# A change to a kernel

A Trainium2 kernel in Tile. Each change is traced through the code before it is run; then its result is given, and at the end why.

## The inputs

From the reference program:

~~~python
D_MODEL = 1024
BATCH = 1
SEQ = 2048
DEPTH = 2
DEC_BATCH = 1
DEC_SEQ = 32
PAST_LEN = 4096
CHUNK = 64
N_A_LAYERS = DEPTH // 2
N_B_LAYERS = DEPTH - N_A_LAYERS
A_HEADS = 8
A_DK = 128
A_DV = 128
A_QK = A_HEADS * A_DK
A_VW = A_HEADS * A_DV
CONV_W = 4
CONV_DIM = 2 * A_QK + A_VW
A_IN = CONV_DIM + A_VW + 2 * A_HEADS
B_Q_HEADS = 16
B_KV_HEADS = 4
B_GROUP = B_Q_HEADS // B_KV_HEADS
B_HD = 64
B_QW = B_Q_HEADS * B_HD
B_KVW = B_KV_HEADS * B_HD
B_IN = 2 * B_QW
WINDOW = 128
WINDOW_CHUNKS = WINDOW // CHUNK
ROPE_DIMS = B_HD // 4
ROPE_THETA = 500000.0
DN_ALPHA = (2 * DEPTH) ** 0.25
DN_BETA = (8 * DEPTH) ** -0.25
LN_EPS = 1e-5
RMS_EPS = 1e-6
kernel_name = 'yoco_gdn_swa_sink_stream_step'
_drawn_inputs = setup_inputs
def setup_inputs(seed: int = 0) -> dict:
    key = jax.random.key(seed)
    ks = jax.random.split(key, 24)
    def nrm(k, shape, scale):
        return jax.random.normal(k, shape, jnp.float32) * scale
    cache_rows = min(WINDOW, PAST_LEN)
    dt = jnp.exp(jax.random.uniform(ks[9], (N_A_LAYERS, A_HEADS), jnp.float32,
                                    minval=math.log(1e-3), maxval=math.log(1e-1)))
    return {
        'x_prompt': nrm(ks[0], (BATCH, SEQ, D_MODEL), 1.0),
        'x_sample': nrm(ks[1], (DEC_BATCH, DEC_SEQ, D_MODEL), 1.0),
        'state_delta': nrm(ks[2], (N_A_LAYERS, DEC_BATCH, A_HEADS, A_DK, A_DV), A_DK ** -0.5),
        'state_conv': nrm(ks[3], (N_A_LAYERS, DEC_BATCH, CONV_W - 1, CONV_DIM), 1.0),
        'cache_k': nrm(ks[4], (DEC_BATCH, cache_rows, B_KV_HEADS, B_HD), 1.0),
        'cache_v': nrm(ks[5], (DEC_BATCH, cache_rows, B_KV_HEADS, B_HD), 1.0),
        'a_w_in': nrm(ks[6], (N_A_LAYERS, D_MODEL, A_IN), D_MODEL ** -0.5),
        'a_conv_w': nrm(ks[7], (N_A_LAYERS, CONV_W, CONV_DIM), CONV_W ** -0.5),
        'a_log': jnp.log(jax.random.uniform(ks[8], (N_A_LAYERS, A_HEADS), jnp.float32, minval=1.0, maxval=16.0)),
        'a_dt_bias': dt + jnp.log(-jnp.expm1(-dt)),
        'a_norm_w': 1.0 + nrm(ks[10], (N_A_LAYERS, A_DV), 0.02),
        'a_w_out': nrm(ks[11], (N_A_LAYERS, A_VW, D_MODEL), (A_VW ** -0.5) * DN_BETA),
        'a_ln_g': 1.0 + nrm(ks[12], (N_A_LAYERS, D_MODEL), 0.02),
        'a_ln_b': nrm(ks[13], (N_A_LAYERS, D_MODEL), 0.02),
        'b_w_kv': nrm(ks[14], (D_MODEL, 2 * B_KVW), D_MODEL ** -0.5),
        'b_w_in': nrm(ks[15], (N_B_LAYERS, D_MODEL, B_IN), D_MODEL ** -0.5),
        'b_sinks': nrm(ks[16], (N_B_LAYERS, B_Q_HEADS), 0.5),
        'b_w_out': nrm(ks[17], (N_B_LAYERS, B_QW, D_MODEL), (B_QW ** -0.5) * DN_BETA),
        'b_ln_g': 1.0 + nrm(ks[18], (N_B_LAYERS, D_MODEL), 0.02),
        'b_ln_b': nrm(ks[19], (N_B_LAYERS, D_MODEL), 0.02),
    }
def setup_inputs(seed=0):
    import zlib
    import numpy as np
    out = dict(_drawn_inputs(seed))
    spreads = {}
    factors = {'a_norm_w': 8.0,
     'a_ln_g': 2.879,
     'a_ln_b': 2.677,
     'b_sinks': 64.0,
     'b_ln_g': 8.416,
     'b_ln_b': 8.252}
    for name, (base, spread) in spreads.items():
        noise = np.random.default_rng([zlib.crc32(name.encode()), seed]).standard_normal(out[name].shape)
        drawn = base * np.exp(spread * noise) if base else spread * noise
        out[name] = __import__('jax').numpy.asarray(drawn.astype(out[name].dtype))
    for name, factor in factors.items():
        out[name] = (out[name] * factor).astype(out[name].dtype)
    return out
~~~

## The kernel

This version passes the check below. Parts that the changes do not touch are left out, as marked.

~~~python
import itertools
import math
import types
from contextlib import ExitStack
import numpy as np
import concourse.bass as bass
import concourse.tile as tile
from concourse import mybir
F32 = mybir.dt.float32
F32R = mybir.dt.float32r
I32 = mybir.dt.int32
AF = mybir.ActivationFunctionType
ALU = mybir.AluOpType
AX = mybir.AxisListType
PSUM = bass.MemoryType.PSUM
# ... lines 16 to 21 left out
TB = 416
NB = NT // TB
KC = D // 128
# ... lines 25 to 30 left out
def new_pool(tc, es, name, bufs=1, space=None, side=None):
    kw = {"reuse_waits": "tile"}
    if side is not None:
        kw["side"] = side
    if space is not None:
        kw["space"] = space
    return es.enter_context(tc.tile_pool(name=name, bufs=bufs, **kw))
def fetch_weights(nc, pool, src):
    raw = pool.tile([128, KC, 128], F32, tag="w_raw", name="w_raw", bufs=1)
# ... lines 40 to 45 left out
    sub.tensor_tensor(out=lo[:], in0=raw[:], in1=hi[:], op=ALU.subtract)
# ... lines 47 to 52 left out
    for s, raw in raws:
        nc.scalar.copy(h[:, s, :], raw)
        sub.tensor_tensor(out=l[:, s, :], in0=raw, in1=h[:, s, :], op=ALU.subtract)
# ... lines 56 to 69 left out
def drain(gen):
    for _ in gen:
        pass
class P1:
    FREE = 15
    def __init__(self, tc, left, right, mid, I, O, T, G):
        self.tc, self.nc, self.I, self.O, self.T, self.G = tc, tc.nc, I, O, T, G
# ... lines 77 to 82 left out
        self.one = one = new_pool(tc, mid, "p1_one", 1, side="right")
# ... lines 84 to 91 left out
        raw = one.tile([128, KC, 16], F32, tag="th", name="wab_raw")
# ... lines 93 to 117 left out
        return (self.ppl if self.turn % 3 == 0 else self.ppr).tile([128, 512], F32, tag="ps", name="ps")
    def qkv(self):
        nc, I, T, G, big, one = self.nc, self.I, self.T, self.G, self.big, self.one
# ... lines 121 to 167 left out
        nc, T, one = self.nc, self.T, self.one
# ... lines 169 to 198 left out
    def ordered(self, R, parts):
        nc, I = self.nc, self.I
        w = split_weights(nc, self.wp, I["w_in"][self.FREE + 1], nc.gpsimd)
        raw = fetch_weights(nc, self.wp, I["w_in"][self.FREE + 2])
        matrices = None
        for i in range(self.FREE + 1, 24):
# ... lines 205 to 208 left out
            for b in range(NB):
# ... lines 210 to 215 left out
                if i == self.FREE + 2 and b == 1:
                    drain(last)
# ... lines 218 to 220 left out
            last = c
            R, w = nxt, following
        self.room = self.one, ("parts", "gtmp")
# ... lines 224 to 226 left out
    def decays(self):
        nc, G, T = self.nc, self.G, self.T
# ... lines 229 to 232 left out
        def load(m):
            t, q = todo[m]
            n, hs = min(128, NT - t * 128), slice(q * 4, q * 4 + 4)
            if m % 2:
                E = both[:, m // 2 % 2]
            else:
                E = self.one.tile([128, 4, 128], F32, tag=("parts", "sel")[m // 2 % 2], name="E")
            nc.sync.dma_start(E[:, :, :n], T["gcum"][t, hs, :n].partition_broadcast(128))
            return E, t, n, hs
        ahead = [load(0), load(1), load(2)]
# ... lines 243 to 260 left out
        ps = self.ps()
# ... lines 262 to 299 left out
    def subtract(self):
# ... lines 301 to 305 left out
        raw = self.fetched
# ... lines 307 to 318 left out
        return self.ppl.tile([128, 512], F32, tag="ps", name="ps")
def gates(nc, I, T, G, abT, gtmp, one, pt):
    V = nc.vector
# ... lines 322 to 329 left out
    V.tensor_tensor(out=x, in0=abT[:, :, 0:8], in1=bcast(dtb), op=ALU.add)
    V.scalar_tensor_tensor(out=e, in0=x, scalar=-1.0, in1=x, op0=ALU.mult, op1=ALU.min)
    nc.scalar.activation(e, e, AF.Exp)
    V.tensor_scalar(out=s, in0=e, scalar1=2.0, scalar2=None, op0=ALU.add)
    V.reciprocal(out=s, in_=s)
    V.tensor_tensor(out=s, in0=s, in1=e, op=ALU.mult)
    V.tensor_tensor(out=w, in0=s, in1=s, op=ALU.mult)
    V.tensor_scalar(out=r, in0=w, scalar1=1.0 / 15.0, scalar2=None, op0=ALU.mult)
    for c in (13, 11, 9, 7, 5, 3):
        V.scalar_tensor_tensor(out=r, in0=r, scalar=1.0 / c, in1=w, op0=ALU.add, op1=ALU.mult)
    V.tensor_scalar(out=r, in0=r, scalar1=1.0, scalar2=2.0, op0=ALU.add, op1=ALU.mult)
    V.tensor_tensor(out=r, in0=r, in1=s, op=ALU.mult)
    V.scalar_tensor_tensor(out=r, in0=x, scalar=0.0, in1=r, op0=ALU.max, op1=ALU.add)
    V.scalar_tensor_tensor(out=r, in0=r, scalar=-1.0, in1=bcast(al), op0=ALU.mult, op1=ALU.mult)
    nc.gpsimd.memset(G["ekd"][:, NTT - 1, :], 0.0)
    nc.scalar.activation(w, abT[:, :, 8:16], AF.Exp, scale=-1.0)
    V.tensor_scalar(out=w, in0=w, scalar1=1.0, scalar2=None, op0=ALU.add)
    V.reciprocal(out=G["cc"], in_=w)
    ps = pt.tile([128, 512], F32, tag="tp", name="g_ps")
# ... lines 349 to 361 left out
    V.tensor_tensor(out=gl, in0=gl, in1=gc, op=ALU.subtract)
    nc.scalar.activation(G["ekd"][:, 0:NTT - 1, :], gl[:, 0:NTT - 1, :], AF.Exp)
    nc.scalar.activation(G["ekd"][:32, NTT - 1, :], gl[:32, NTT - 1, :], AF.Exp)
    V.tensor_scalar(out=G["ngc"][:], in0=gc, scalar1=-1.0, scalar2=None, op0=ALU.mult)
# ... lines 366 to 375 left out
    V = nc.vector
# ... lines 377 to 379 left out
    V.tensor_scalar(out=ei, in0=xi, scalar1=23, scalar2=None, op0=ALU.logical_shift_right)
    V.tensor_scalar(out=mi, in0=xi, scalar1=0x7FFFFF, scalar2=0x3F800000, op0=ALU.bitwise_and, op1=ALU.bitwise_or)
    V.tensor_copy(s[:], ei)
    V.tensor_scalar(out=e[:], in0=s[:], scalar1=-127.0, scalar2=math.log(2.0), op0=ALU.add, op1=ALU.mult)
    V.tensor_tensor(out=out, in0=out, in1=e[:], op=ALU.add)
    V.tensor_scalar(out=s[:], in0=m[:], scalar1=1.0, scalar2=None, op0=ALU.add)
    V.reciprocal(out=s[:], in_=s[:])
    V.scalar_tensor_tensor(out=s[:], in0=m[:], scalar=-1.0, in1=s[:], op0=ALU.add, op1=ALU.mult)
    V.tensor_tensor(out=m[:], in0=s[:], in1=s[:], op=ALU.mult)
    V.tensor_scalar(out=r[:], in0=m[:], scalar1=1.0 / 15.0, scalar2=None, op0=ALU.mult)
    for c in (13, 11, 9, 7, 5, 3):
        V.scalar_tensor_tensor(out=r[:], in0=r[:], scalar=1.0 / c, in1=m[:], op0=ALU.add, op1=ALU.mult)
    V.tensor_scalar(out=r[:], in0=r[:], scalar1=1.0, scalar2=2.0, op0=ALU.add, op1=ALU.mult)
    V.tensor_tensor(out=r[:], in0=r[:], in1=s[:], op=ALU.mult)
    V.tensor_tensor(out=out, in0=out, in1=r[:], op=ALU.add)
def norms(nc, G, parts, sel, kind, one, pt):
    V = nc.vector
    ps = pt.tile([128, 512], F32, tag="tp", name="n_ps")
# ... lines 398 to 403 left out
    V.tensor_scalar(out=x[:].rearrange("p (t h) -> p t h", h=H), in0=pv.rearrange("p h t -> p t h"),
                    scalar1=4e-6, scalar2=None, op0=ALU.add)
    xv = x[:].rearrange("p (t h) -> p t h", h=H)
    if kind == 0:
        V.tensor_scalar(out=G["eq"][:], in0=xv, scalar1=128.0 * RMS_EPS, scalar2=None, op0=ALU.mult)
# ... lines 409 to 411 left out
    V.scalar_tensor_tensor(out=G["hn"][:], in0=xv, scalar=0.5, in1=rv, op0=ALU.mult, op1=ALU.mult)
    V.reciprocal(out=x[:], in_=x[:])
    V.tensor_tensor(out=G["cc"], in0=G["cc"], in1=xv, op=ALU.mult)
    V.tensor_tensor(out=G["ekd"][:], in0=G["ekd"][:], in1=G["cc"], op=ALU.mult)
    add_log(nc, G["ngc"][:].rearrange("p t h -> p (t h)"), G["cc"].rearrange("p t h -> p (t h)"), one, 128, w)
def newton_steps(nc, pool, x, y, n, w, tag):
    V = nc.vector
    t = pool.tile([128, w], F32, tag=tag + "_t", name=tag + "_t")
    V.tensor_scalar(out=y[:n].bitcast(I32), in0=x[:n].bitcast(I32), scalar1=1, scalar2=None,
                    op0=ALU.logical_shift_right)
    yield
    V.tensor_scalar(out=y[:n].bitcast(I32), in0=y[:n].bitcast(I32), scalar1=-1, scalar2=0x5F3759DF,
                    op0=ALU.mult, op1=ALU.add)
    yield
    for _ in range(3):
        V.scalar_tensor_tensor(out=t[:n], in0=x[:n], scalar=-0.5, in1=y[:n], op0=ALU.mult, op1=ALU.mult)
        yield
        V.tensor_tensor(out=t[:n], in0=t[:n], in1=y[:n], op=ALU.mult)
        yield
        V.scalar_tensor_tensor(out=y[:n], in0=t[:n], scalar=1.5, in1=y[:n], op0=ALU.add, op1=ALU.mult)
        yield
def newton_column(nc, pool, x, y, n, tag):
    V = nc.vector
    t = pool.tile([128, 1], F32, tag=tag + "_t", name=tag + "_t")
    h = pool.tile([128, 1], F32, tag=tag + "_h", name=tag + "_h")
    V.tensor_scalar(out=y[:n].bitcast(I32), in0=x[:n].bitcast(I32), scalar1=1, scalar2=None,
                    op0=ALU.logical_shift_right)
    yield
    V.tensor_scalar(out=y[:n].bitcast(I32), in0=y[:n].bitcast(I32), scalar1=-1, scalar2=0x5F3759DF,
                    op0=ALU.mult, op1=ALU.add)
    yield
    V.tensor_scalar(out=h[:n], in0=x[:n], scalar1=-0.5, scalar2=None, op0=ALU.mult)
    yield
    for _ in range(3):
        V.tensor_scalar(out=t[:n], in0=h[:n], scalar1=y[:n, 0:1], scalar2=y[:n, 0:1], op0=ALU.mult, op1=ALU.mult)
# ... lines 447 to 456 left out
class LateGate:
# ... lines 458 to 460 left out
    def multiply(self, m):
# ... lines 462 to 469 left out
        if self.unit % 4 == 0:
            drain(self.gen)
# ... lines 472 to 490 left out
    def subtract(self, m):
# ... lines 492 to 497 left out
    STEPS = {"GA0": multiply, "GA1": multiply, "GA2": multiply, "GA3": multiply, "gth": tanh, "gz1": weigh, "gz2": keep,
             "WH": cast, "WL": subtract}
    def plan(self, order, first, whole):
        self.todo = [(name, m) for m in range(16)
                     for name in ("WH", "WL", "GA0", "GA1", "GA2", "GA3", "gth", "gz1", "gz2")]
        self.whole, self.shift = whole, whole - first - dict(order)["GA3"]
# ... lines 504 to 526 left out
"""
# ... lines 528 to 558 left out
    def load(self, ch, name, halves=(0, 1)):
        nc, T, n, ti = self.nc, self.T, ch.n, ch.ti
        own = ch.pool is not None and name not in "zE"
        w = n if own else 128
        if name in ("gb", "k"):
            if own:
                t = ch.pool.tile([128, 8, w], F32, tag="c" + name, name=name, bufs=1)
            else:
                t = self.four.tile([128, 8, w], F32, tag=name, name=name, bufs=1 if name == "gb" else self.BUFS)
            ch.__dict__[name] = t
            src = T["grow"][ti, :, :n].partition_broadcast(128) if name == "gb" else T["k"][ti, :, :, :n]
            nc.sync.dma_start(t[:, :, :n], src)
        elif name == "E":
            ch.E = self.two.tile([128, 8, 128], F32, tag="E", name="E")
            nc.sync.dma_start(ch.E[:n, :, :n], T["E"][ti, :n, :, :n])
        else:
            for q in halves:
                if own:
                    t = ch.pool.tile([128, 4, w], F32, tag=f"c{name}{q}", name=name, bufs=1)[:]
                elif name == "q":
                    t = self.four.tile([128, 4, w], F32, tag="q", name="q", bufs=5)[:]
                else:
                    t = self.sml.tile([128, 4, w], F32, tag="vz", name=name, bufs=3)[:]
                ch.__dict__.setdefault(name, {})[q] = t
                nc.sync.dma_start(t[:, :, :n], T[name][ti, :, q * 4:q * 4 + 4, :n])
# ... lines 584 to 613 left out
    def chain(self, ch, P, a, z, tag):
        n, L, Tt = ch.n, ch.L, ch.Tt
        k, tm = ch.tm if tag is None else (a // 8 * 8, None)
        if tm is None:
            tm = self.sml.tile([128, 32 - k, 8], F32, tag=tag, name="tm")
            ch.tm = k, tm
        for j in range(a, z):
            i0, w = j + 1, j // 4 + 1
            sh = [n, 31 - j, w]
            P.tensor_tensor(out=tm[:n, i0 - k:, :w], in0=L[:n, i0:, j:j + 1].to_broadcast(sh),
                            in1=Tt[:n, j:j + 1, :w].to_broadcast(sh), op=ALU.mult)
            P.tensor_tensor(out=Tt[:n, i0:, :w], in0=Tt[:n, i0:, :w], in1=tm[:n, i0 - k:, :w], op=ALU.subtract)
            yield
    def early(self, ch, j):
        cut = [ch.split * i // 6 for i in range(7)]
        drain(self.chain(ch, self.nc.gpsimd, cut[j], cut[j + 1], "tm" if j == 0 else None))
    def late(self, ch, j):
        cut = [ch.split + (31 - ch.split) * i // 3 for i in range(4)]
        drain(self.chain(ch, self.nc.vector, cut[j], cut[j + 1], "ta" if j == 0 else None))
# ... lines 633 to 742 left out
    def output(self, ch, q):
        n, op = ch.n, ch.__dict__.pop(f"op{q}")
        if "o" not in ch.__dict__:
            ch.o = self.two.tile([128, 8, 128], F32, tag="o", name="o", bufs=1)
            ch.X = self.two.tile([128, 8], F32, tag="Xo", name="Xo")
# ... lines 748 to 764 left out
    def mean(self, ch):
        n, X = ch.n, ch.X
        self.nc.vector.scalar_tensor_tensor(out=X[:n], in0=X[:n], scalar=1.0 / 128, in1=self.G["eq"][:n, ch.ti, :],
                                            op0=ALU.mult, op1=ALU.add)
    def root(self, ch):
        ch.r = self.two.tile([128, 8], F32, tag="ro_y", name="ro_y")
        drain(newton_steps(self.nc, self.sml, ch.X, ch.r, ch.n, 8, "ro"))
# ... lines 772 to 787 left out
    def steps(self):
# ... lines 789 to 799 left out
        for q in range(2):
            two = {"G": self.blocks, "N": self.weighted, "gq": self.pairs, "at": self.inside, "ks": self.recall,
# ... lines 802 to 827 left out
    def run(self, chunks, S, gate, second, side, done):
        order = [(t[:t.index("+")], int(t[t.index("+") + 1:])) for t in self.ORDER.split()]
        steps, last = self.steps(), len(chunks) - 1
# ... lines 831 to 957 left out
class OutNorm:
# ... lines 959 to 982 left out
    def tile(self, parts, r, n, tail=False):
        nc, V = self.nc, self.nc.vector
        ghi, glo = parts
        st = self.two.tile([128, 2, 6], F32, tag="st", name="st")
        w = self.w
        for c in range(2):
            cs = slice(c * 512, c * 512 + 512)
            ps = self.pp.tile([128, 512], F32, tag="po", name="po")
            for k in range(KC):
                out_products(nc, ps, ghi, glo, (w[0][:, k, cs], w[1][:, k, cs]), k, n)
                if k % 2 == 1:
                    yield (4 if n <= 64 else 6) * 0.227
            add_products(nc, r, glo, ps, cs, n)
            V.bn_stats(out=st[:n, c, :], in_=r[:n, cs])
        mv = self.two.tile([128, 2], F32, tag="mv", name="mv")
        V.bn_aggr(out=mv[:n], in_=st[:n])
        ve = self.two.tile([128, 1], F32, tag="ve", name="ve")
        V.tensor_scalar(out=ve[:n], in0=mv[:n, 1:2], scalar1=LN_EPS, scalar2=None, op0=ALU.add)
        rs = self.two.tile([128, 1], F32, tag="ln_y", name="ln_y")
        drain(newton_column(nc, self.two, ve, rs, n, "ln"))
        tabs = self.tabs
        if not tail:
            nb = self.two.tile([128, 1], F32, tag="nb", name="nb")
            V.scalar_tensor_tensor(out=nb[:n], in0=mv[:n, 0:1], scalar=-1.0, in1=rs[:n], op0=ALU.mult, op1=ALU.mult)
            nc.scalar.activation(r[:n], r[:n], AF.Identity, bias=nb[:n, 0:1], scale=rs[:n, 0:1])
            nc.gpsimd.tensor_tensor(out=r[:n], in0=r[:n], in1=tabs[0][:n], op=ALU.mult)
            nc.gpsimd.tensor_tensor(out=r[:n], in0=r[:n], in1=tabs[1][:n], op=ALU.add)
        else:
            for c in range(2):
                cs = slice(c * 512, c * 512 + 512)
                V.scalar_tensor_tensor(out=r[:n, cs], in0=r[:n, cs], scalar=mv[:n, 0:1], in1=tabs[0][:n, cs],
                                       op0=ALU.subtract, op1=ALU.mult)
                V.scalar_tensor_tensor(out=r[:n, cs], in0=r[:n, cs], scalar=rs[:n, 0:1], in1=tabs[1][:n, cs],
                                       op0=ALU.mult, op1=ALU.add)
        yield r
class O1:
    def __init__(self, tc, es, I, O, T, G):
# ... lines 1020 to 1023 left out
        self.room = lambda: self.on.one.tile([128, KC, 128], F32, tag="g", name="hT")
# ... lines 1025 to 1028 left out
    def turned(self, h, c0, row, n):
        nc, T = self.nc, self.T
        hT = self.room()
        for q in range(2):
# ... lines 1033 to 1037 left out
            copy(hT[:, q * 4:q * 4 + 4, :n], tr[:, :, :n])
            if q == 1:
                nc.sync.dma_start(T["hT"][:, :, c0:c0 + n].rearrange("h p t -> p h t"), hT[:, :, :n])
            yield 0.44
    def tiles(self, tiles, ready, more):
        late = iter(())
# ... lines 1044 to 1048 left out
        for i, t in enumerate(tiles):
# ... lines 1050 to 1053 left out
            ahead = self.fetch(*tiles[i + 1]) if i + 1 < len(tiles) else None
            following = self.rows(*tiles[i + 1]) if i + 1 < len(tiles) else None
            self.on.queue = self.nc.sync
            for j, out in enumerate(self.on.tile(got, r, t[2], True)):
                if isinstance(out, float):
                    yield out
                    if j == 3 and ahead is not None:
                        ahead = self.on.split(ahead, tiles[i + 1][2])
                    if j >= 6:
                        yield from itertools.islice(late, 1)
            self.nc.sync.dma_start(self.T["h"][t[1]:t[1] + t[2], :], out[:t[2]])
            late = self.turned(out, *t)
            got, r = ahead, following
            if i + 2 == len(tiles):
                yield from more(1)
        yield from more(2)
# ... lines 1070 to 1076 stand in the diff
        self.res0 = new_pool(tc, right, "p2_res0", 1, side="right")
        self.wk = new_pool(tc, right, "p2_wk", 9, side="right")
        self.ring = [new_pool(tc, right, "p2_wa", 1, side="right")]
# ... lines 1080 to 1086 stand in the diff
        self.sub = self.nc.gpsimd
    def open_left(self, left):
# ... lines 1089 to 1094 stand in the diff
    def raw_act(self, k, b):
        t = self.wk.tile([128, TB], F32, tag="o", name="act_raw")
        self.nc.sync.dma_start(t[:], self.T["hT"][k, :, b * TB:(b + 1) * TB])
        return t
    def load0(self):
        h, l = (self.res0.tile([128, KC, TB], F32R, tag=t, name=t) for t in ("act_hi", "act_lo"))
        self.x0 = h, l
        for k in range(KC):
            t = self.raw_act(k, 0)
            self.part(t[:], h[:, k, :], l[:, k, :], self.nc.gpsimd)
    def part(self, raw, hi, lo, sub):
        self.nc.scalar.copy(hi, raw)
        sub.tensor_tensor(out=lo, in0=raw, in1=hi, op=ALU.subtract)
    def operand(self, raw):
# ... lines 1109 to 1111 left out
        self.part(raw, hi[:], lo[:], self.sub)
# ... lines 1113 to 1120 left out
        yield self.operand(raw[:, 4:8])
    def sevens(self, raws):
        r1, r2 = raws
        a, b = slice(0, 4), slice(4, 8)
# ... lines 1125 to 1131 stand in the diff
        yield self.operand(s1[:])
        P.tensor_tensor(out=r2[:, a], in0=r1[:, a], in1=r2[:, a], op=ALU.subtract)
        yield self.operand(r2[:, a])
        yield self.operand(r2[:, b])
# ... lines 1136 to 1167 stand in the diff
        def fetch():
            s.raw = self.fetch(i)
        def prep():
            s.gen = s.gen or self.halves(s.raw)
            return next(s.gen)
        def rhs(half):
            ks = slice(half * 4, half * 4 + 4)
            return self.x0[0][:, ks], self.x0[1][:, ks]
        def bank(half):
            if half == 0:
                s.ps = new_ps()
            return s.ps[:, :TB]
        def after():
            c = self.out()
            self.nc.scalar.activation(c[:], s.ps[:, :TB], AF.Copy, scale=self.scale(i))
            self.finish(c, i, 0)
        new = types.SimpleNamespace
        return [new(fetch=fetch, prep=prep, rhs=lambda: rhs(0), ps=lambda: bank(0), start=True, stop=False, after=None, paired=False),
                new(fetch=None, prep=prep, rhs=lambda: rhs(1), ps=lambda: bank(1), start=False, stop=True, after=after, paired=False)]
    def group(self, i, c, d):
        nc, V, f = self.nc, self.nc.vector, self.scale(i)
        s = types.SimpleNamespace(raw=None, gen=None, o={})
        def fetch():
            s.raw = self.fetch(i), self.fetch(i + 1)
        def prep():
            s.gen = s.gen or self.sevens(s.raw)
            return next(s.gen)
# ... lines 1195 to 1201 stand in the diff
        def copied(name, key):
            t = s.o[key] = self.out()
            nc.scalar.activation(t[:], s.o[name][:, :TB], AF.Copy, scale=f)
            return t
        def added(name, key):
            t = s.o.pop(key)
            V.scalar_tensor_tensor(out=t[:], in0=s.o[name][:, :TB], scalar=f, in1=t[:], op0=ALU.mult, op1=ALU.add)
            return t
        def after7():
            copied("X", "u3")
            self.finish(added("Z", "u3"), i + 1, d)
        steps = {"P1": ("b11", "X", True, lambda: copied("X", "p1")),
                 "P2": ("b21", "Y", True, lambda: self.finish(added("Y", "p1"), i, c)),
                 "P6": ("t2", "X", False, lambda: copied("X", "u2")),
                 "P5": ("t1", "Z", True, None),
                 "P7": ("t3", "X", False, after7),
                 "P4": ("t4", "X", False, lambda: self.finish(copied("X", "c"), i + 1, c)),
                 "P3": ("b22", "Z", False, lambda: self.finish(added("Z", "u2"), i, d))}
        out = {}
        for n, (act, b, start, after) in steps.items():
            out[n] = types.SimpleNamespace(fetch=fetch if n == "P1" else None, prep=prep, rhs=lambda act=act: self.x[act],
                                           ps=bank(b), start=start, stop=True, after=after, paired=True)
        return out
    def groups(self, tiles, c, d):
        out, last = [], None
        for i in tiles:
            g = self.group(i, c, d)
            if last:
                out += [g["P1"], last["P4"], g["P2"], last["P3"]]
# ... lines 1231 to 1233 left out
            last = g
        return out, last["P4"], last["P3"]
    def plan(self, first, late_ps):
        def singles(tiles, ps):
            return [p for i in tiles for p in self.single(i, ps)]
        tiles = range(0, 20, 2)
# ... lines 1240 to 1261 stand in the diff
            yield next(self.main)
    def ps(self):
        return self.ppr.tile([128, 512], F32, tag="ps", name="ps")
    def stream(self, products):
        look, ahead = self.LOOK, self.LOOK + self.FETCH
        n = len(products)
        for m in range(n + ahead):
            j = m - self.FETCH
# ... lines 1270 to 1273 left out
            p = m - ahead
            if p < 0:
                continue
            if products[p].paired:
                drain(self.side)
                next(self.beside, None)
            yield from self.multiply(products[p])
            if products[p].after:
                products[p].after()
            for _ in range(self.STEPS):
                next(self.side, None)
            self.settle(self.now)
            self.now += 1
            yield 1.13
    kept, turns = False, 0
    now, later, side, beside = 0, (), iter(()), iter(())
    def settle(self, until):
        due, self.later = ([x for x in self.later if (x[0] <= until) == d] for d in (True, False))
        for _, f in due:
            f()
    def delay(self, f, n=None):
        self.later = [*self.later, (self.now + (n or self.DELAY), f)]
    def out_weights(self):
        nc, I, T, w = self.nc, self.I, self.T, D // 2
        for k in range(KC):
# ... lines 1299 to 1308 stand in the diff
        ps = p.ps()
        for k in range(4):
            nc.tensor.matmul(ps, hi[:, k, :], xh[:, k, :], start=p.start and k == 0, stop=False, skip_group_check=True)
# ... lines 1312 to 1315 left out
    def scale(self, i):
        return 1.0 if i < self.Q else 0.125 if i < self.Z else 0.5
    def finish(self, c, i, b):
        nc, T, ts = self.nc, self.T, slice(b * TB, b * TB + TB)
# ... lines 1320 to 1324 left out
        elif i < self.Q:
            self.delay(lambda: self.turn(c, i - self.V, b))
        elif i < self.Z:
# ... lines 1328 to 1332 left out
        else:
            t = self.out()
            nc.scalar.activation(t[:], c[:], AF.Tanh)
            nc.vector.scalar_tensor_tensor(out=c[:], in0=t[:], scalar=1.0, in1=c[:], op0=ALU.add, op1=ALU.mult)
            self.delay(lambda: nc.sync.dma_start(T["bz"][i - self.Z, :, ts], c[:]))
    def regroup(self, c, j, ts, dst):
        nc, row = self.nc, self.T["rows"][j]
        self.delay(lambda: nc.sync.dma_start(row[:, ts], c[:]))
        n = 128 // len(dst)
        for m, d in enumerate(dst):
            src = row[m * n:m * n + n, ts].rearrange("(g r) n -> g r n", r=16)
            self.delay(lambda d=d, src=src: nc.sync.dma_start(d, src), self.DELAY + 4)
    def rope(self, a, n, b):
        nc, V = self.nc, self.nc.vector
        cs = self.tab.tile([128, 2, TB], F32, tag="cs", name="cs")
        nc.sync.dma_start(cs[:], self.I["cs"][b])
        s = self.out()
# ... lines 1350 to 1362 stand in the diff
class Attention:
    EARLY = 3
    LATE = 5
    def __init__(self, tc, left, I, O, T, G):
        self.tc, self.nc, self.I, self.O, self.T, self.G = tc, tc.nc, I, O, T, G
        nc, V = tc.nc, tc.nc.vector
        L = "left"
        self.one = one = new_pool(tc, left, "t_one", 1, side=L)
        self.two = new_pool(tc, left, "t_two", 3, side=L)
        self.thr = new_pool(tc, left, "t_thr", 4, side=L)
        self.first = new_pool(tc, left, "t_wo", 1, side=L)
        self.ps_s = new_pool(tc, left, "t_ps", 1, PSUM, side=L)
        self.ps_t = new_pool(tc, left, "t_pt", 2, PSUM, side=L)
# ... lines 1376 to 1388 stand in the diff
        self.pend = []
        self.data = {}
    def weights(self, pool, a, z):
        w = pool.tile([128, 2, z - a, D], F32R, tag="wo", name="wo")
        self.w += [w[:, :, k] for k in range(z - a)]
        for k in range(a, z):
            self.nc.sync.dma_start(w[:, :, k - a].bitcast(F32), self.T["wob"][:, k].rearrange("a p d -> p a d"))
            yield
    def early_weights(self):
        return self.weights(self.first, 0, self.EARLY)
    def middle_weights(self, left):
        return self.weights(new_pool(self.tc, left, "t_wo2", 1, side="left"), self.EARLY, self.LATE)
    def open_right(self, right):
        tc, I = self.tc, self.I
        R = "right"
        self.oone = new_pool(tc, right, "u_one", 1, side=R)
        self.otwo = new_pool(tc, right, "u_two", 2, side=R)
# ... lines 1406 to 1412 left out
    def load_values(self, a, z):
        src = self.T["bv"][0:NP, :].rearrange("(c k) (h x) -> k c h x", k=64, h=2)
# ... lines 1415 to 1417 left out
    def next_bank(self):
        self.turns += 1
        return self.out_bank(self.turns % 2)
    def out_bank(self, i):
        return self.ps_o.tile([128, 512], F32, tag=("oa", "ob")[i], name="ot")
    def place_sinks(self, p, units, n, sinks):
        if self.held.get(p) != (n, sinks):
            self.held[p] = n, sinks
            src = self.sinks[:, sinks:sinks + 2 * units].rearrange("r (h u) t -> r h u t", h=2)
            self.nc.scalar.copy(self.S[p][:, :, :units, n - 1:n + 1], src)
    def open_softmax(self, S):
        x = types.SimpleNamespace(S=S, n=S.shape[3])
        x.e = self.thr.tile([128, 2, S.shape[2], 193], F32, tag="e", name="e", bufs=2)
        x.P = self.thr.tile([128, 2, 384], F32, tag="P", name="P", bufs=3)
# ... lines 1432 to 1517 left out
    def sampled_keys(self):
        nc, I, T, one, two = self.nc, self.I, self.T, self.one, self.two
# ... lines 1520 to 1531 left out
    def sampled_scores(self, p):
        nc = self.nc
        ks, _, _, qs, _ = self.sampled
# ... lines 1535 to 1554 left out
    def sampled_values(self, pts):
        nc = self.nc
        _, vc, vn, _, zs = self.sampled
# ... lines 1558 to 1636 left out
    def run(self, gates, opened):
        order = list(range(8, 32)) + list(range(8))
        last = len(order)
        P, pts, soft = {}, {}, {}
        gate = iter(gates)
        def fill(n):
            for _ in range(n):
                next(gate, None)
        def score(i, p):
            if i <= last:
                P[i, p], soft[i, p] = self.scores(order[i], p) if i < last else self.sampled_scores(p)
        def sinks(i, p):
            if i < last:
                self.place_sinks(p, 2, self.keys(order[i])[1] * 64, p * 4)
            elif i == last:
                self.place_sinks(p, 1, 160, 8 + 2 * p)
        def largest(i, p):
            if i <= last:
                self.largest(soft[i, p])
        def exps(i, p):
            if i <= last:
                self.exps(soft[i, p])
                sinks(i + 1, p)
        def shares(i, p):
            if i <= last:
# ... lines 1662 to 1664 left out
        def turn(i, p):
            x = P.pop((i, p))
            pts[i, p] = self.turned(order[i], x) if i < last else self.sampled_turned(x)
        def copies(i, p):
            if i < last:
# ... lines 1670 to 1675 left out
        def step(n):
            for _ in range(n if norm[1] else 0):
                next(norm[1], None)
        def early(i, p):
            score(i, p)
            largest(i, p)
# ... lines 1682 to 1688 stand in the diff
        early(0, 1)
        fill(2)
        shares(0, 1)
        early(1, 0)
        turn(0, 0)
        copies(0, 0)
        fill(2)
# ... lines 1696 to 1699 left out
        po = done = following = stored = None
        for i in range(last):
            c = (i + 1) % 2
            if i >= 3 and c == 0:
                done, po = po, following
# ... lines 1705 to 1708 left out
            elif i % 2 == 0:
                if i + 4 < last:
                    self.start(order[i + 4])
                    self.gate(order[i + 4])
                if i + 4 == last:
# ... lines 1714 to 1719 left out
            score(i + 2, 0)
            turn(i + 1, 0)
            copies(i + 1, 0)
            largest(i + 2, 0)
# ... lines 1724 to 1730 stand in the diff
            if i >= 4:
                x = po if c else done
                if x:
# ... lines 1734 to 1762 left out
        self.pend.append(self.sampled_values(got(last)))
# ... lines 1764 to 1809 left out
def program(tc, I, O, T, G):
    nc = tc.nc
    left, right, mid = ExitStack(), ExitStack(), ExitStack()
# ... lines 1813 to 1828 left out
    ahead = Ahead(tc, mid, left, I, O, T, G).inverses(chunks[:2])
    next(ahead)
    p1.parts = new_pool(tc, mid, "p1_wo", 2, side="right"), "wo_parts"
    with tc.manual_schedule(engines={ET.PE, ET.DVE}):
        for _ in range(18):
            next(z)
        for i, _ in enumerate(ahead):
# ... lines 1836 to 1844 left out
    right.close()
    delta = Delta(tc, right, I, O, T, G)
    S = delta.sampled(zp)
    sent = set()
    o1 = []
    def side(o):
        if o is None:
            left.close()
            o1.append(O1(tc, left, I, O, T, G))
        else:
            next(o1[0].on.rest, None)
            if o1[0].steps == 16:
                o1[0].on.tabs = o1[0].on.tables()
            o1[0].steps += 1
    def outputs():
        tiles = [(t * 128, t * 128, min(128, NT - t * 128)) for t in range(NTT)]
        yield from o1[0].tiles(tiles, lambda t: t[0] in sent, more)
    def more(i):
        if i == 0:
            p2[0].load0()
        else:
            yield from p2[0].go(4 * i)
    p2 = []
    second = Filler(outputs())
    def done(ch):
        sent.add(ch.t0)
    with tc.manual_schedule(engines={ET.PE, ET.DVE, ET.Activation}):
        delta.run(chunks, S, LateGate(p1, zp, w, raw), second, side, done)
    right.close()
    hp = new_pool(tc, right, "o1_hT", 1, side="right")
    o1[0].room = lambda: hp.tile([128, KC, 128], F32, tag="hT", name="hT")
    front, spare = ExitStack(), ExitStack()
# ... lines 1877 to 1883 stand in the diff
    left.close()
    p2 = p2[0]
# ... lines 1886 to 1892 stand in the diff
    spare.close()
# ... lines 1894 to 1900 stand in the diff
                att.load_keys(12, 32)
                att.load_values(12, 32)
                early = att.early_weights()
            elif m == 6:
                next(early)
            elif m == 8:
                drain(early)
# ... lines 1908 to 1911 left out
        drain(p2.main)
        p2.settle(1 << 30)
        yield
    def opened():
        right.close()
        att.open_right(right)
        late_weights = att.load_late()
        next(late_weights)
        first = att.finish(*att.pend.pop(0))
# ... lines 1921 to 1923 left out
        return first
# ... lines 1925 to 1933 left out
    right.close()
def make_consts(tc, I, pool):
    nc = tc.nc
# ... lines 1937 to 1942 stand in the diff
OUT_SHAPES = {
    "conv": (128, 24, 6),
    "p_delta": (8, 128, 128),
# ... lines 1946 to 1954 left out
def host_inputs(inp):
# ... lines 1956 to 1978 left out
    wk = wkv[:, :256].reshape(KC, 128, 2, 2, 2, 2, 16).transpose(4, 1, 0, 5, 2, 3, 6).reshape(2, 128, KC, 128)
# ... lines 1980 to 1983 left out
    out["b_w"] = c(np.concatenate([wk, wv, wq, wz], 0))
# ... lines 1985 to 2024 left out
def kernel(**inputs):
# ... lines 2026 to 2033 left out
    for k, shape in OUT_SHAPES.items():
        O[k] = nc.dram_tensor(f"out_{k}", shape, F32, kind="ExternalOutput").ap()
# ... lines 2036 to 2065 left out
~~~

## The check

Each version is built for the chip and then run in the instruction-level simulator with its race detector on. The run must end, and the outputs must be finite and agree with the reference within bounds. A version can fail by a data race, a semaphore race, a deadlock, NaN or inf, wrong values, a read of memory that it has not written, or a refusal by the build. The simulator fills memory that was never written with NaN and refuses most reads of bytes that still belong to an earlier tile. Tile gives a tile its slot at its first write; tiles of one tag take their slots in the order in which the code first writes them, while other ready work may be reordered; a deadlock over slots is found when the kernel is built. The race detector takes semaphore waits and drains, with what follows from them, as order. Queue order serves between TensorE's matmuls and transposes, except in the row-tile case below; on another engine it does not order a compute instruction's write after an earlier compute instruction's read, whatever the distance. It also counts as data races, when nothing orders them, two engines on one PSUM bank and 32-partition quadrant, reads included; two matmuls from different row tiles of one tiling mode into one bank and quadrant; and two Pool instructions in which different Q7 cores both read or both write the same 16 partitions, the cores being counted from each operand's start partition. A wait on an engine's compute instruction covers its earlier compute instructions. Most reads of SBUF or PSUM bytes last written under another tensor's name are refused, padding included.

## Change 1, to the kernel above

~~~diff
--- before.py
+++ after.py
@@ -1070,7 +1070,7 @@
         yield from late
 class P2:
     K, V, Q, Z = 0, 2, 4, 12
-    LOOK, FETCH, DELAY, STEPS = 4, 4, 2, 3
+    LOOK, FETCH, DELAY, STEPS = 4, 4, 3, 3
     def __init__(self, tc, right, front, spare, I, O, T, G):
         self.tc, self.nc, self.I, self.O, self.T = tc, tc.nc, I, O, T
         self.ident = G["ident"]
@@ -1080,7 +1080,7 @@
         self.raws = [new_pool(tc, right, "p2_raw", 2, side="right")]
         self.ring.append(new_pool(tc, front, "p2_wb", 1, side="right"))
         self.raws.append(new_pool(tc, spare, "p2_raw2", 2, side="right"))
-        self.sums = new_pool(tc, spare, "p2_sums", 1, side="right")
+        self.wsums = new_pool(tc, spare, "p2_sums", 1, side="right")
         self.ppr = new_pool(tc, spare, "p2_psr", 2, PSUM, side="right")
         self.slots = 8
         self.place = 0
@@ -1089,6 +1089,7 @@
         self.res = new_pool(self.tc, left, "p2_res", 1, side="left")
         self.tab = new_pool(self.tc, left, "p2_tab", 1, side="left")
         self.px = new_pool(self.tc, left, "p2_px", 2, PSUM, side="left")
+        self.pz = new_pool(self.tc, left, "p2_pz", 2, PSUM, side="left")
         self.py = new_pool(self.tc, left, "p2_py", 1, PSUM, side="left")
     def out(self):
         return self.wk.tile([128, TB], F32, tag="o", name="o")
@@ -1125,7 +1126,7 @@
         P = self.nc.gpsimd
         yield self.operand(r1[:, a])
         yield self.operand(r1[:, b])
-        s1, s2 = (self.sums.tile([128, 4, 128], F32, tag=t, name=t) for t in ("s1", "s2"))
+        s1, s2 = (self.wsums.tile([128, 4, 128], F32, tag=t, name=t) for t in ("s1", "s2"))
         P.tensor_tensor(out=s1[:], in0=r2[:, a], in1=r2[:, b], op=ALU.add)
         P.tensor_tensor(out=s2[:], in0=s1[:], in1=r1[:, a], op=ALU.subtract)
         yield self.operand(s2[:])
@@ -1136,32 +1137,40 @@
         P.tensor_tensor(out=r1[:, b], in0=r1[:, b], in1=s2[:], op=ALU.subtract)
         yield self.operand(r1[:, b])
     ACTS = ("b11", "b21", "t2", "t1", "t3", "t4", "b22")
-    def build(self, c, d):
-        nc, P = self.nc, self.nc.gpsimd
-        x = {n: tuple(self.res.tile([128, 4, TB], F32R, tag=n + t, name=n + t) for t in "hl") for n in self.ACTS}
-        self.x = x
-        yield
+    def operands(self):
+        self.x = {n: tuple(self.res.tile([128, 4, TB], F32R, tag=n + t, name=n + t) for t in "hl") for n in self.ACTS}
+    def slice(self, name, k, raw):
+        h, l = self.x[name]
+        self.part(raw[:], h[:, k, :], l[:, k, :], self.nc.vector)
+    def columns(self, c):
         for k in range(4):
-            def part(name, raw, sub):
-                self.part(raw[:], x[name][0][:, k, :], x[name][1][:, k, :], sub)
-            b11, b12, b22, b21 = (self.raw_act(i, b) for i, b in ((k, c), (k, d), (4 + k, d), (4 + k, c)))
-            part("b11", b11, nc.vector)
+            for name, i in (("b11", k), ("b21", 4 + k)):
+                self.slice(name, k, self.raw_act(i, c))
             yield
-            P.tensor_tensor(out=b11[:], in0=b12[:], in1=b11[:], op=ALU.subtract)
-            part("b21", b21, nc.vector)
+    def sums(self, c, d):
+        P, V = self.nc.gpsimd, self.nc.vector
+        def load(k):
+            return [self.raw_act(i, b) for i, b in ((k, c), (k, d), (4 + k, d), (4 + k, c))]
+        def take(P, out, a, b):
+            P.tensor_tensor(out=out[:], in0=a[:], in1=b[:], op=ALU.subtract)
+        ahead = load(0)
+        for k in range(4):
+            b11, b12, b22, b21 = ahead
+            take(P, b11, b12, b11)
             yield
-            part("b22", b22, nc.vector)
-            P.tensor_tensor(out=b12[:], in0=b22[:], in1=b12[:], op=ALU.subtract)
+            take(V, b12, b22, b12)
+            self.slice("b22", k, b22)
             yield
-            P.tensor_tensor(out=b22[:], in0=b22[:], in1=b11[:], op=ALU.subtract)
-            part("t1", b11, nc.vector)
+            take(P, b22, b22, b11)
+            ahead = load(k + 1) if k < 3 else None
+            self.slice("t1", k, b11)
             yield
-            P.tensor_tensor(out=b21[:], in0=b21[:], in1=b22[:], op=ALU.subtract)
-            part("t2", b22, nc.vector)
+            take(P, b21, b21, b22)
+            self.slice("t3", k, b12)
             yield
-            part("t3", b12, nc.vector)
+            self.slice("t2", k, b22)
             yield
-            part("t4", b21, nc.vector)
+            self.slice("t4", k, b21)
             yield
     def single(self, i, new_ps):
         s = types.SimpleNamespace(raw=None, gen=None, ps=None)
@@ -1195,7 +1204,7 @@
         def bank(name):
             def get():
                 if name not in s.o:
-                    pool = self.px if name == "X" else self.py
+                    pool = {"X": self.px, "Y": self.py, "Z": self.pz}[name]
                     s.o[name] = pool.tile([128, 512], F32, tag=name, name=name)
                 return s.o[name][:, :TB]
             return get
@@ -1240,22 +1249,26 @@
         one, a4, a3 = self.groups(tiles, 1, 2)
         two, b4, b3 = self.groups(tiles, 3, 4)
         between = singles([i for i in range(self.Z) if i not in first], self.ps)
-        last = singles([self.Z], self.ps)
+        last = singles([self.Z + 1], self.ps)
         begin = last[0].fetch
         def fetch():
             self.kept = True
             begin()
         last[0].fetch = fetch
-        done = a3.after
-        def after():
-            done()
-            self.side = self.build(3, 4)
-        a3.after = after
-        early = [*singles(first, self.ps), *one, between[0], a4, between[1], a3, *between[2:], *two, last[0], b4, last[1], b3]
-        late = singles(range(self.Z + 1, self.Z + 8), late_ps)
+        self.then(one[-4], self.columns(3))
+        self.then(a3, self.sums(3, 4))
+        early = [*singles(first, self.ps), *one, between[0], a4, a3, *between[1:], *two, last[0], b4, last[1], b3]
+        late = singles(range(self.Z + 2, self.Z + 8), late_ps)
         self.place = (3 - len(early) - len(late)) % 8
         self.main = self.stream(early + late)
         self.left = 2 * len(early)
+    def then(self, p, gen):
+        done = p.after
+        def after():
+            if done:
+                done()
+            self.side = itertools.chain(self.side, gen)
+        p.after = after
     def go(self, n):
         for _ in range(n):
             self.left -= 1
@@ -1299,10 +1312,10 @@
             for c in (slice(0, w), slice(w, D)):
                 t = self.tab.tile([128, 2, w], F32R, tag="wo", name="wo_parts")
                 nc.sync.dma_start(t[:, 1].bitcast(F32), I["b_w_out"][k][:, c])
-                self.delay(lambda t=t: self.part(t[:, 1].bitcast(F32), t[:, 0], t[:, 1], nc.gpsimd), 4)
+                self.delay(lambda t=t: self.part(t[:, 1].bitcast(F32), t[:, 0], t[:, 1], nc.gpsimd), 3)
                 self.delay(lambda t=t, k=k, c=c: nc.sync.dma_start(
-                    T["wob"][:, k, :, c].rearrange("a p d -> p a d"), t[:].bitcast(F32)), 6)
-                for _ in range(7):
+                    T["wob"][:, k, :, c].rearrange("a p d -> p a d"), t[:].bitcast(F32)), 5)
+                for _ in range(8):
                     yield
     def multiply(self, p):
         nc, (hi, lo), (xh, xl) = self.nc, p.w, p.rhs()
@@ -1350,13 +1363,13 @@
         V.stream_shuffle(s[:n], a[:n], [(i + 8) % 16 + i // 16 * 16 for i in range(32)])
         nc.gpsimd.tensor_tensor(out=s[:n], in0=s[:n], in1=cs[:n, 1, :], op=ALU.mult)
         V.tensor_tensor(out=a[:n], in0=a[:n], in1=cs[:n, 0, :], op=ALU.mult)
-        V.tensor_tensor(out=a[:n], in0=a[:n], in1=s[:n], op=ALU.add)
+        self.delay(lambda: V.tensor_tensor(out=a[:n], in0=a[:n], in1=s[:n], op=ALU.add))
     def turn(self, c, half, b):
         nc, w = self.nc, TB // 4
         tp = self.py.tile([128, 4, 128], F32, tag="tp", name="tp")
         for j in range(4):
             nc.tensor.transpose(tp[:w, j, :], c[:, j * w:j * w + w], self.ident[:, :])
-        v = self.tab.tile([128, 4, 128], F32, tag="v", name="v")
+        v = self.tab.tile([128, 4, 128], F32, tag="v", name="v", bufs=2)
         nc.scalar.copy(v[:w], tp[:w])
         self.delay(lambda: nc.sync.dma_start(
             self.T["bv"][b * TB:(b + 1) * TB, half * 128:half * 128 + 128].rearrange("(j t) x -> t j x", j=4), v[:w]))
@@ -1376,13 +1389,7 @@
         self.ps_o = new_pool(tc, left, "t_po", 1, PSUM, side=L)
         self.kT = one.tile([128, 2, NP], F32, tag="kT", name="kT")
         self.vd = one.tile([128, 32, 2, 64], F32, tag="vd", name="vd")
-        raw = one.tile([128, 12], F32, tag="sinks", name="sinks")
-        for i in range(2):
-            nc.sync.dma_start(raw[i * 64:i * 64 + 64, 0:8], I["sinks"][i].partition_broadcast(64))
-        for i in range(4):
-            nc.sync.dma_start(raw[i * 32:i * 32 + 32, 8:12], I["sinks_s"][i].partition_broadcast(32))
-        self.sinks = one.tile([128, 12, 2], F32, tag="twice", name="twice")
-        V.tensor_copy(self.sinks[:], raw[:].unsqueeze(2).to_broadcast([128, 12, 2]))
+        self.sinks = G["sinks"]
         self.S = [self.ps_s.tile([128, 2, 2, 256], F32, tag=f"S{p}", name="S") for p in range(2)]
         self.w = []
         self.held = {}
@@ -1682,7 +1689,7 @@
             exps(i, p)
         sinks(0, 0)
         sinks(0, 1)
-        fill(4)
+        fill(3)
         early(0, 0)
         fill(2)
         shares(0, 0)
@@ -1724,7 +1731,7 @@
             exps(i + 2, 0)
             shares(i + 1, 1)
             if i < 3:
-                fill(2)
+                fill(1)
             if po:
                 self.product(po, c, 0)
             old = None
@@ -1877,7 +1884,7 @@
     p2.append(P2(tc, right, front, spare, I, O, T, G))
     o1[0].bank = p2[0].ps
     later = []
-    p2[0].plan((5, 6, 7, 9, 10, 11, 1), lambda: later[0].next_bank())
+    p2[0].plan((5, 6, 7, 9, 10, 11, 1, 12), lambda: later[0].next_bank())
     with tc.manual_schedule(engines={ET.PE}):
         with tc.manual_schedule(engines={ET.DVE}):
             second.rest()
@@ -1886,7 +1893,8 @@
     with tc.manual_schedule(engines={ET.PE, ET.DVE, ET.Activation, ET.Pool, ET.SP}):
         p2.open_left(left)
         p2.sub = nc.vector
-        p2.side, p2.beside = p2.build(1, 2), p2.out_weights()
+        p2.operands()
+        p2.side, p2.beside = itertools.chain(p2.columns(1), p2.sums(1, 2)), p2.out_weights()
         drain(p2.go(p2.left))
         p2.settle(1 << 30)
     left.close()
@@ -1894,7 +1902,7 @@
     att = Attention(tc, left, I, O, T, G)
     later.append(att)
     def gates():
-        for m in range(14):
+        for m in range(12):
             next(p2.main)
             next(p2.main)
             if m == 4:
@@ -1937,6 +1945,13 @@
     G = {}
     G["ident"] = pool.tile([128, 128], F32, tag="ident", name="ident")
     nc.sync.dma_start(G["ident"][:], I["ident"])
+    raw = pool.tile([128, 12], F32, tag="sinks", name="sinks")
+    for i in range(2):
+        nc.sync.dma_start(raw[i * 64:i * 64 + 64, 0:8], I["sinks"][i].partition_broadcast(64))
+    for i in range(4):
+        nc.sync.dma_start(raw[i * 32:i * 32 + 32, 8:12], I["sinks_s"][i].partition_broadcast(32))
+    G["sinks"] = pool.tile([128, 12, 2], F32, tag="twice", name="twice")
+    nc.vector.tensor_copy(G["sinks"][:], raw[:].unsqueeze(2).to_broadcast([128, 12, 2]))
     for name in ("hn", "eq", "ekd", "egl", "ngc"):
         G[name] = pool.tile([128, NTT, H], F32, tag=name, name="t_" + name)
     return G
~~~

### Trace

1. Hunks in order.
 - `DELAY` goes from 2 to 3.
 - The attribute `sums` becomes `wsums`.
 - A PSUM pool `pz` with 2 bufs is added.
 - `build` is replaced by `operands`, `slice`, `columns` and `sums`, which use tag "o" of `wk` and the `res` tiles.
 - Bank "Z" moves from `py` to `pz`.
 - `plan` reorders the products and uses the new `then`.
 - `out_weights` changes its delays to 3 and 5, with 8 yields.
 - The last add of `rope` is delayed, and "v" gets 2 bufs.
 - The sinks move to `make_consts`.
 - The fills become 3 and 1.
 - `first` gains tile 12.
 - `operands` and the chained side are set up after `open_left`.
 - The gates loop runs 12 times.

2. Names. Does the method `sums` collide with the pool? The pool is now `self.wsums`, and `sevens` uses that name. `def slice` lives in the class namespace, so `slice(0, 4)` inside a method still finds the builtin. No fault here.

3. PSUM. `ppr` has 2 banks ("ps"), `px` 2, `pz` 2, and `py` 1 each for "Y" and "tp". The sum is 8, the number of banks the Trainium skill gives per partition. `left.close()` precedes `open_left`, so the earlier left pools are gone. It fits on the printed lines.

4. Coverage of block 0. `first` = 5,6,7,9,10,11,1,12; `between` = 0,2,3,4,8; `last` = 13; late = 14..19. That makes 20 tiles, each once. Late has 12 products at two yields each (`self.left = 2 * len(early)`), so 24 nexts match `range(12)`. Whether the fills still exhaust the gates depends on left-out lines.

5. Sinks. `raw` is `[128, 12]`. The first loop fills columns 0:8 on partitions 0..127, the second fills 8:12 on four groups of 32. `tensor_copy` then reads only written bytes, and `self.sinks` has the same shape as before.

6. Rope. The add is put into `later` at now+3. The store in `regroup` is also at now+3, and `settle` keeps list order. With `rope` called before `regroup`, the add comes first. The call lines in `finish` are left out.

7. Operand reuse. `one[-4]` should be the previous group's P3. P7 reads X after P6 and Z after P5 (`after7` copies X and adds Z), so P7 is last of the three that follow, whatever the order of P6 and P5. P1 (b11) and P2 (b21) of the last group have been issued by then, so `columns(3)` rewrites tiles with no later reader in that group. `sums(3, 4)` starts after `a3`, when t1..t4 and b22 have been read. Tile orders these write-after-reads.

8. Slots of tag "o". `wk` has 9 bufs, and `raw_act` and `out` share the tag. `sums` now loads four tiles ahead while the four current ones are partly alive. Can more than 9 be needed at once? Every engine involved (PE, DVE, Activation, Pool, SP) is under `manual_schedule`, so each follows code order.

9. First use, `sums(1, 2)`. `more` consumes 4 + 8 = 12 yields, so products 0..5 precede it if nothing else steps `main`. Side steps start at product 6, three each. Columns take steps 1..4, so step 3 of k=0, the one with `load(k + 1)`, falls at product 8. The steps for t3 and t2 run in that same product, before any new output. Left alive, if tiles 9 and 10 have an s, are b21, 4 loads, tile 9's c and s at product 7, and product 5's c until its store: 8. At product 9 that old c is gone, and on the same condition another c and s make 9. This trip then just fits, and products 10 and 12 repeat it.

10. Second use, `sums(3, 4)`. The tail of `early` there is `*one, between[0], a4, a3, *between[1:]`. Call a3's product N. Then a4 is N-1, `between[0]` (first half, `after=None`) is N-2, and `one[-1]` = P7 is N-3.
 - P7 finishes tile 19, which is ≥ Z, so its store is `self.delay(lambda: nc.sync.dma_start(T["bz"]...` at (N-3)+3 = N.
 - a4's store is due at N+2 and a3's at N+3.
 - `stream` runs `after()`, then three side steps, then `settle(self.now)`. P7's store is therefore emitted on SP after the side steps of product N.

11. Side steps at N. The old side was drained, so the chain enters `sums` at once.
 - Step 1: `load(0)` takes 4 slots. Live: P7's, a4's and a3's tiles plus 4 = 7. The tanh temporary frees on DVE.
 - Step 2: b12 is rewritten and b22 sliced.
 - Step 3: `take(P, b22, b22, b11)`, then `ahead = load(k + 1)`, then the slice of t1, which ends b11.
 After that b12, b22 and b21 still have readers (t3, t2, t4). Needed: 3 pending outputs + 3 + 4 loads = 10 against 9 slots. Two loads fit at once, a third when b11 is released, and the fourth (k=1's b21) waits on SP.

12. Who could free a slot?
 - P7's store is on SP behind the blocked load, and the stores of a4 and a3 are later still.
 - b12, b22 and b21 are freed by `self.slice("t3"...)`, "t2" and "t4". Each begins with `nc.scalar.copy` on Activation, and all are emitted in the side steps of N+1.
 - Product N+1 is `between[1]`, the second half of tile 0. Its `after` does `c = self.out()` and `nc.scalar.activation(c[:], ...)` before the side steps. That is a first write to tag "o", later in code than the blocked load, and all 9 slots are held.
 Activation waits for a slot, the slices sit behind it, and SP waits for the slices or for its own later stores. This is a cycle.

13. Does the old position of P7's store escape it? With `DELAY` 2 the store would be out at N-1, leaving 2 + 3 + 4 = 9. The delay of 3 and the load-ahead combine to 10, and the removal of `between[1]` between a4 and a3 puts its output at N+1, ahead of the slices. No printed line emits the store earlier, and PE or DVE progress frees none of the nine.

14. Remaining places. "v" with 2 bufs adds 2 KiB; the space total cannot be formed. In `out_weights`, the part at +3 precedes the store at +5, and the next tile comes 8 yields later. `drain` of `columns(3)` loads two tiles at a time with no output in between, so it proceeds.

15. Weighing. The slot count at `a3` exceeds `wk` by one on every schedule that keeps code order, and it is found when the kernel is built, before any value is computed. The forecast is a deadlock over the slots of tag "o" at the second `sums`. The remaining doubt is the left-out lines of `groups` and `finish`.

Verdict before the run: it deadlocks (chance of passing: 20 in 100).

### Result

The version deadlocked.

~~~text
DeadlockException: Deadlock detected!
Tile ps_15866 (needed by I-15867, InstMatmult from kernel.py::1324) is waiting for a slot of tag 'ps' (without tag= or offset=, a tile's tag is its name) of pool 'p2_psr' (bufs=2); all of that tag's slots are held by ps_15687, ps_15807.
Tile act_raw_15763 (needed by I-15764, InstDMACopy from kernel.py::1098) is waiting for a slot of tag 'o' of pool 'p2_wk' (bufs=9); all of that tag's slots are held by act_raw_15746, act_raw_15748, act_raw_15750, act_raw_15757, act_raw_15759, act_raw_15761, o_15632, o_15672, o_15716.
If the tiles on a line above must be live at the same time, raise bufs= for their tag or give some of them another tag.
  line 2051, in kernel: with tile.TileContext(nc, schedule_with_timeline_sim=True) as tc, ExitStack() as es:
~~~

## Trying a fix

Step 11 found it: act_raw_15763 is the blocked fourth load; act_raw_15746, 15748, 15750 are the surviving raw tiles, 15757, 15759, 15761 the placed loads, o_15632, o_15672, o_15716 the pending outputs. The load must follow the slice of t2. The ps_15866 line likely follows from step 12's stall.

~~~diff
--- before.py
+++ after.py
@@ -1163,5 +1163,4 @@
             yield
             take(P, b22, b22, b11)
-            ahead = load(k + 1) if k < 3 else None
             self.slice("t1", k, b11)
             yield
@@ -1170,4 +1169,5 @@
             yield
             self.slice("t2", k, b22)
+            ahead = load(k + 1) if k < 3 else None
             yield
             self.slice("t4", k, b21)
~~~

After the slice of t2 only b21 remains of the old four. At N+1 and again at N+3 the count is b21, four loads and at most four outputs (a4, a3, c, s; then a3, c, s, c): nine of nine. In the first use the load stays in product 8, after more releases. No space is added. An uncounted output in left-out lines, or a hidden later fault in the shortened gates loop, remains the risk. Chance of passing: 77 in 100.

The patched version deadlocked.

~~~text
DeadlockException: Deadlock detected!
Tile ot_17977 (needed by I-17979, InstMatmult from kernel.py::1629) is waiting for a slot of tag 'ob' of pool 't_po' (bufs=1); all of that tag's slots are held by ot_17933.
Tile zs_18158 (needed by I-18159, InstDMACopy from kernel.py::1587) is waiting for a slot of tag 'zs' (without tag= or offset=, a tile's tag is its name) of pool 't_two' (bufs=3); all of that tag's slots are held by zs_17708, zs_17710, zs_17974.
If the tiles on a line above must be live at the same time, raise bufs= for their tag or give some of them another tag.
  line 2051, in kernel: with tile.TileContext(nc, schedule_with_timeline_sim=True) as tc, ExitStack() as es:
~~~

### A second try, on top of the first

The first fault is gone; another one that it hid now shows, in `Attention.run`. One gate step is one product, so `fill(3)` and three `fill(2)` stop after nine products, likely with no left-out fill: tile 18 has its first half in a bank and its second half waits for `fill(1)`. Its `next_bank` call is the fifth, so the bank is "ob", likely ot_17933. The loop's matmul for ot_17977 wants "ob" at `i` 0, before that `fill(1)`. PE stalls; zs_18158, whose slots zs_17708, zs_17710 and zs_17974 hold, likely follows. The odd fills set it off. Restoring only `fill(4)` would leave tile 19 in "oa" across `i` 1, so a repair must keep both fills even.

~~~diff
--- before.py
+++ after.py
@@ -1690,5 +1690,5 @@
         sinks(0, 0)
         sinks(0, 1)
-        fill(3)
+        fill(4)
         early(0, 0)
         fill(2)
@@ -1732,5 +1732,5 @@
             shares(i + 1, 1)
             if i < 3:
-                fill(1)
+                fill(2)
             if po:
                 self.product(po, c, 0)
~~~

Ten products precede the loop and two run at `i` 0, so each late tile frees its bank within one fill, tile 19's "oa" included. Twelve products plus the tail need 13 steps of the 16, if each step yields once, so the last delayed stores are emitted too. No space is added. Remaining risk: left-out bank users, or a value or race fault that the build hid. Chance of passing: 76 in 100.

The patched version passed the check.

The run confirms that both deadlocks are gone; it was not on a chip. It tested neither fill alone, and the bank reading rests on left-out lines, the unhedged "One gate step is one product" included. "a repair must keep both fills even" is too strong: `fill(3)` with one later pre-loop `fill(2)` made 3 also totals ten. "The odd fills set it off" says too much: by the try's own reading the reported stop comes before the first `fill(1)`, so `fill(3)` alone sets it off. "The load must follow the slice of t2" is too strong as well: the message itself names more bufs as another way. The patch cures the faults but gives up the change's smaller fills and the load's early issue.

## Why change 1 failed

Two rules decide the case, the first from the checker's statement and its messages, the second inferred from them and from code order. A tile needs a free slot of its tag at its first write, and under `manual_schedule` whatever frees that slot may not stand behind the blocked instruction in its queue or in a queue that waits for it. Before the change, `build` loaded the next four raw tiles only after the last slice of the current ones, and `DELAY` 2 emitted P7's store a product earlier.

The second fault follows the same rule on a PSUM bank. A late tile takes its bank in its first half and gives it back after its second, so a fill that stops between the halves leaves the bank held while `run` goes on. The fills of 4 and 2 were even, so by the likely reading of one product per gate step no late tile was cut.

On a chip. The build stops while the instructions are being ordered, so no program exists and nothing reaches a chip.

The trace in hindsight. For the first fault the forecast was right. Steps 10 to 12 decided it, and the message bears out their count.

The trace missed the second fault. Step 4 counted the steps of the gates loop and asked whether the fills exhaust it, but not where within a tile each fill stops. Step 15 then left doubt only on `groups` and `finish`, while `run` held another deadlock.

Step 9 likely miscounts: "tile 9's c and s at product 7, and product 5's c until its store: 8". `finish` calls `rope` only for tiles 0, 4 and 8, so tiles 9 and 10 have no s. The count is then 7 at products 8 and 9, which still fits. The calls in `finish` (steps 6 and 9) and the place of P7 (steps 7 and 10) rested on left-out lines; the message's three held outputs agree with the latter. The patched version leaves these readings untested one by one.

To carry over. When a change lengthens store delays or loads ahead in a pool whose tag also serves outputs, count the live tiles at each first write to that tag, in code order per engine. Where the count passes its bufs, check that whatever frees the needed slot is not queued behind that write or behind another instruction that waits for it, such as a later first write to the same tag. When it alters how many steps a generator is given at a time, check which slots or banks it holds where each batch stops.
